# A change to a kernel

A Trainium2 kernel in Tile. Each change is traced through the code before it is run; then its result is given, and at the end why.

## The inputs

From the reference program:

~~~python
D_MODEL = 1024
BATCH = 1
SEQ = 256
DEPTH = 1
HEAD_DIM = 64
SWA_HEADS = 4
SWA_KV_HEADS = 2
SWA_WINDOW = 128
SWA_BLOCK = 128
MOBA_HEADS = 4
MOBA_BLOCK = 256
MOBA_TOPK = 3
MOBA_QCHUNK = 64
DN_HEADS = 4
DN_HEAD_DIM = 128
DN_CONV = 4
DN_CHUNK = 64
D_FF = 2816
FFN_CONV = 3
NORM_EPS = 1e-6
NEG_INF = -1e30
SWA_Q = SWA_HEADS * HEAD_DIM
SWA_KV = SWA_KV_HEADS * HEAD_DIM
MOBA_W = MOBA_HEADS * HEAD_DIM
DN_W = DN_HEADS * DN_HEAD_DIM
MIX_WIDTH = SWA_Q + MOBA_W + DN_W
IN_SPLIT_SIZES = (SWA_Q, SWA_KV, SWA_KV, MOBA_W, MOBA_W, MOBA_W, 3 * DN_W, DN_W, DN_HEADS, DN_HEADS)
IN_WIDTH = SWA_Q + 2 * SWA_KV + 3 * MOBA_W + 4 * DN_W + 2 * DN_HEADS
kernel_name = 'hybrid_swa_moba_gdn_block'
_drawn_inputs = setup_inputs
def setup_inputs(seed: int = 0) -> dict:
    key = jax.random.key(seed)
    ks = jax.random.split(key, 16)
    f32 = jnp.float32
    def nrm(k, shape, scale):
        return jax.random.normal(k, shape, f32) * scale
    dt = jnp.exp(jax.random.uniform(ks[6], (DEPTH, DN_HEADS), f32)
                 * (math.log(0.1) - math.log(0.001)) + math.log(0.001))
    return {
        'x': nrm(ks[0], (BATCH, SEQ, D_MODEL), 1.0),
        'mix_pre_norm': 1.0 + nrm(ks[1], (DEPTH, D_MODEL), 0.05),
        'w_in': nrm(ks[2], (DEPTH, D_MODEL, IN_WIDTH), D_MODEL ** -0.5),
        'swa_sinks': nrm(ks[3], (DEPTH, SWA_HEADS), 0.5),
        'dn_conv_w': nrm(ks[4], (DEPTH, DN_CONV, 3 * DN_W), DN_CONV ** -0.5),
        'dn_a_log': jnp.log(jax.random.uniform(ks[5], (DEPTH, DN_HEADS), f32, 1.0, 16.0)),
        'dn_dt_bias': dt + jnp.log(-jnp.expm1(-dt)),
        'dn_norm': 1.0 + nrm(ks[7], (DEPTH, DN_HEAD_DIM), 0.05),
        'w_out': nrm(ks[8], (DEPTH, MIX_WIDTH, D_MODEL), MIX_WIDTH ** -0.5),
        'mix_post_norm': 1.0 + nrm(ks[9], (DEPTH, D_MODEL), 0.05),
        'ffn_pre_norm': 1.0 + nrm(ks[10], (DEPTH, D_MODEL), 0.05),
        'w_up': nrm(ks[11], (DEPTH, D_MODEL, 2 * D_FF), D_MODEL ** -0.5),
        'ffn_conv_w': nrm(ks[12], (DEPTH, FFN_CONV, 2 * D_FF), FFN_CONV ** -0.5),
        'ffn_conv_b': nrm(ks[13], (DEPTH, 2 * D_FF), 0.02),
        'w_down': nrm(ks[14], (DEPTH, D_FF, D_MODEL), D_FF ** -0.5),
        'ffn_post_norm': 1.0 + nrm(ks[15], (DEPTH, D_MODEL), 0.05),
    }
def setup_inputs(seed=0):
    import zlib
    import numpy as np
    out = dict(_drawn_inputs(seed))
    spreads = {}
    factors = {'ffn_conv_b': 3.456}
    for name, (base, spread) in spreads.items():
        noise = np.random.default_rng([zlib.crc32(name.encode()), seed]).standard_normal(out[name].shape)
        drawn = base * np.exp(spread * noise) if base else spread * noise
        out[name] = __import__('jax').numpy.asarray(drawn.astype(out[name].dtype))
    for name, factor in factors.items():
        out[name] = (out[name] * factor).astype(out[name].dtype)
    return out
~~~

## The kernel

This version passes the check below.

~~~python
from contextlib import ExitStack
import concourse.bass as bass
import concourse.tile as tile
from concourse import mybir
from concourse._compat import with_exitstack
F32 = mybir.dt.float32
F32R = mybir.dt.float32r
I32 = mybir.dt.int32
AF = mybir.ActivationFunctionType
ALU = mybir.AluOpType
AX = mybir.AxisListType
P = 128
S = 256
NT = S // P
D = 1024
KT = D // P
H = 4
FF = 2816
NP = FF // P
EPS = 1e-6
BIG = 1e30
N_GDN = 12
N_ATT = 7
W_BVA = 392
PRM = 8 + 8 + 48 + 44 * 4
C_ID, C_U, C_MC, C_MS, C_LV = 0, 128, 256, 384, 512
C_AB = C_LV + 6 * 32
C_SL = C_AB + 512
C_W = C_SL + 4
HL = 5
@with_exitstack
def hybrid_block(ctx: ExitStack, tc, a):
    nc = tc.nc
    V, A, G, T = nc.vector, nc.scalar, nc.gpsimd, nc.tensor
    cp = ctx.enter_context(tc.tile_pool(name="cp", bufs=1))
    wp = ctx.enter_context(tc.tile_pool(name="wp", bufs=3))
    ps = ctx.enter_context(tc.tile_pool(name="ps", bufs=4, space=bass.MemoryType.PSUM))
    def mm(name):
        return ps.tile([P, 512], F32, tag="mm", name=name)
    def sm(name):
        return ps.tile([P, 512], F32, tag="sm", name=name)
    def v4(t):
        return t.rearrange("p (h c) -> p h c", h=H)
    def hs(t, h):
        return t[:, h * P:(h + 1) * P]
    def newton(pool, w, n, name):
        r = pool.tile([P, n], F32, tag=f"nr{n}", name=f"{name}_r")
        V.tensor_scalar(r.bitcast(I32), w.bitcast(I32), -0.5, 1597463007.0 - 2.0 ** 22 - 2.0 ** 31, ALU.mult, ALU.add)
        t = pool.tile([P, n], F32, tag=f"nt{n}", name=f"{name}_t")
        for _ in range(3):
            V.tensor_tensor(t, r, r, ALU.mult)
            V.tensor_tensor(t, t, w, ALU.mult)
            V.scalar_tensor_tensor(r, t, 1.5, r, ALU.subtract, ALU.mult)
        return r
    def rms_scale(pool, parts, name):
        w0 = pool.tile([P, 1], F32, tag="nw0", name=f"{name}_w0")
        V.tensor_scalar(w0, parts[0], -0.5 / D, -0.5 * EPS, ALU.mult, ALU.add)
        w = pool.tile([P, 1], F32, tag="nw", name=f"{name}_w")
        V.scalar_tensor_tensor(w, parts[1], -0.5 / D, w0, ALU.mult, ALU.add)
        s = pool.tile([P, 1], F32, tag="ns", name=f"{name}_s")
        A.activation(s, w, AF.Sqrt, scale=-2.0)
        r = pool.tile([P, 1], F32, tag="nr", name=f"{name}_r")
        V.reciprocal(r, s)
        t = pool.tile([P, 1], F32, tag="nt", name=f"{name}_t")
        V.tensor_scalar(t, r, r, w, ALU.mult, ALU.mult)
        V.scalar_tensor_tensor(r, t, 1.5, r, ALU.add, ALU.mult)
        return r
    def warm(pool, func, src, name):
        t = pool.tile([P, 1], F32, name=name)
        A.activation(t, src, func, scale=0.0)
    def two(pool, tag, name):
        return [pool.tile([P, 1], F32, tag=f"{tag}{j}", name=f"{name}{j}") for j in range(2)]
    def load_split(src, w, name, pool=None, bufs=HL):
        pool = pool or wp
        raw = pool.tile([P, 2048], F32, tag="raw", name=f"{name}_raw")
        nc.sync.dma_start(raw[:, :w] if len(src.shape) == 2 else
                          raw[:, :w].rearrange("p (k c) -> p k c", k=src.shape[1]), src)
        out = []
        step = w // 2 if w > 1024 else w
        for c in range(0, w, step):
            hi = pool.tile([P, 1024], F32R, tag="hi", bufs=bufs, name=f"{name}_hi{c}")
            lo = pool.tile([P, 1024], F32R, tag="lo", bufs=bufs, name=f"{name}_lo{c}")
            A.copy(hi[:, :step], raw[:, c:c + step])
            V.tensor_tensor(lo[:, :step], raw[:, c:c + step], hi[:, :step].bitcast(F32), ALU.subtract)
            out.append((hi, lo))
        return out
    def split_evac(hi, lo, src, scale=None):
        if scale is None:
            A.copy(hi, src)
            V.tensor_tensor(lo, src, hi.bitcast(F32), ALU.subtract)
        else:
            A.activation(hi, src, AF.Copy, scale=scale)
            V.scalar_tensor_tensor(lo, src, scale, hi.bitcast(F32), ALU.mult, ALU.subtract)
    cst = cp.tile([P, C_W], F32, name="cst")
    prm = cp.tile([P, PRM], F32, name="prm")
    row = cp.tile([P, 140], F32, name="row")
    xt = [cp.tile([P, D], F32, name=f"xt{n}") for n in range(NT)]
    nc.sync.dma_start(xt[0], a["x"][0:P, :])
    nc.scalar.dma_start(cst[:, 0:P], a["cst"][:, 0:P])
    nc.sync.dma_start(xt[1], a["x"][P:2 * P, :])
    nc.scalar.dma_start(row, a["row"].to_broadcast([P, 140]))
    nc.scalar.dma_start(prm, a["prm"])
    bias = cst[:, C_AB:C_AB + 512].rearrange("p (g c) -> p g c", g=2)
    qsc = cst[:, C_SL:C_SL + 4]
    ident = cst[:, C_ID:C_ID + P]
    umat = cst[:, C_U:C_U + P]
    w_pre1, w_pre2 = prm[:, 0:8], prm[:, 8:16]
    cw = prm[:, 16:64].rearrange("p (c w) -> p c w", w=4)
    fw = prm[:, 64:64 + 176].rearrange("p (c w) -> p c w", w=4)
    dnn, sinks, alog, dtb = row[:, 0:128], row[:, 128:132], row[:, 132:136], row[:, 136:140]
    hT_hi = cp.tile([P, KT, S], F32R, name="hT_hi")
    hT_lo = cp.tile([P, KT, S], F32R, name="hT_lo")
    mT_hi = cp.tile([P, KT, S], F32R, name="mT_hi")
    mT_lo = cp.tile([P, KT, S], F32R, name="mT_lo")
    def scale_transpose(pool, src, r, w, n, name):
        ts = slice(n * P, (n + 1) * P)
        xn = pool.tile([P, D], F32, tag="big", name=f"{name}_x{n}")
        for j in range(2):
            c = slice(j * 512, (j + 1) * 512)
            V.tensor_scalar(xn[:, c], src[:, c], r, None, ALU.mult)
            pt = sm(f"{name}_p{n}{j}")
            for q in range(4):
                T.transpose(hs(pt, q), xn[:, (4 * j + q) * P:(4 * j + q + 1) * P], ident)
            for q in range(4):
                k = 4 * j + q
                split_evac(hT_hi[:, k, ts], hT_lo[:, k, ts], hs(pt, q), w[:, k:k + 1])
    def passes(hi, lo, hhi, hlo):
        return ((hi, hhi), (hi, hlo), (lo, hhi))
    def proj_cm(pt, w):
        hi, lo = w
        i = 0
        for k in range(KT):
            for x, h in passes(hi, lo, hT_hi, hT_lo):
                T.matmul(pt[:, :S], x[:, k * P:(k + 1) * P], h[:, k, :], start=(i == 0), stop=(i == 3 * KT - 1))
                i += 1
    def proj_tm(pt, ws, n, wd):
        i = 0
        for k in range(KT):
            (hi, lo), c = ws[k // 2], k % 2 * wd
            for x, h in passes(hi, lo, hT_hi, hT_lo):
                T.matmul(pt[:, :wd], h[:, k, n * P:(n + 1) * P], x[:, c:c + wd],
                         start=(i == 0), stop=(i == 3 * KT - 1))
                i += 1
    with ExitStack() as mctx:
        mp = mctx.enter_context(tc.tile_pool(name="mp", bufs=1))
        kp = mctx.enter_context(tc.tile_pool(name="kp", bufs=2))
        for n in range(NT):
            sq = two(kp, "sq", f"n1_sq{n}")
            j0 = kp.tile([P, 512], F32, tag="jk", name=f"n1_j{n}0")
            A.activation(j0, xt[n][:, 0:512], AF.Square, accum_out=sq[0])
            j1 = kp.tile([P, 512], F32, tag="jk", name=f"n1_j{n}1")
            V.tensor_tensor_reduce(out=j1, in0=xt[n][:, 512:], in1=xt[n][:, 512:], scale=1.0, scalar=0.0,
                                   op0=ALU.mult, op1=ALU.add, accum_out=sq[1])
            scale_transpose(kp, xt[n], rms_scale(kp, sq, f"n1{n}"), w_pre1, n, "n1")
        va = mp.tile([P, NT, 384], F32, name="va")
        ba = mp.tile([P, NT, 8], F32, name="ba")
        ws = []
        for c0 in range(0, KT, 4):
            ws += load_split(a["wb"][:, c0:c0 + 4].rearrange("p k c -> p (k c)"), 4 * W_BVA, f"wb{c0}")
        nc.sync.dma_start(cst[:, P:], a["cst"][:, P:])
        for n in range(NT):
            pt = mm(f"pb{n}")
            proj_tm(pt, ws, n, W_BVA)
            V.tensor_copy(ba[:, n, :], pt[:, 384:392])
            A.copy(va[:, n, :], pt[:, :384])
        kT = mp.tile([P, H, S], F32, name="kT")
        qT = mp.tile([P, H, S], F32, name="qT")
        vT = mp.tile([P, H, S], F32, tag="vz", name="vT")
        def conv_tile(c, pt, dst):
            t = kp.tile([P, S], F32, tag="cv", name=f"cv{c}")
            A.activation(t, pt[:, :S], AF.Copy, scale=cw[:, c, 3:4])
            for s in range(1, 4):
                V.scalar_tensor_tensor(t[:, s:], pt[:, :S - s], cw[:, c, 3 - s:4 - s], t[:, s:],
                                       ALU.mult, ALU.add)
            th = kp.tile([P, S], F32, tag="th", name=f"th{c}")
            A.activation(th, t, AF.Tanh, scale=0.5)
            V.scalar_tensor_tensor(dst, th, 1.0, t, ALU.add, ALU.mult)
        def gdn_proj(c0):
            w = load_split(a["wg"][:, c0:c0 + 2].rearrange("p t c -> p (t c)"), 2048, f"wg{c0}")
            for j in range(2):
                c = c0 + j
                pt = mm(f"pg{c}")
                proj_cm(pt, w[j])
                conv_tile(c, pt, (kT, qT, vT)[c // 4][:, c % 4, :])
        gdn_proj(0)
        gdn_proj(2)
        ones = mp.tile([P, P], F32, name="ones")
        G.memset(ones, 1.0)
        ident_r = mp.tile([P, P], F32R, name="ident_r")
        G.tensor_copy(ident_r, ident)
        masks_r = mp.tile([P, 2, P], F32R, name="masks_r")
        G.tensor_copy(masks_r, cst[:, C_MC:C_MC + 2 * P].rearrange("p (m c) -> p m c", m=2))
        def gt(name, pool=kp):
            return pool.tile([P, NT, H], F32, name=name)
        y, th, beta, ab, ex = gt("g_y"), gt("g_th"), gt("g_beta", mp), gt("g_ab"), gt("g_ex")
        V.tensor_tensor(y, ba[:, :, 4:8], dtb.unsqueeze(1).to_broadcast([P, NT, H]), ALU.add)
        A.activation(th, ba[:, :, 0:4], AF.Tanh, scale=0.5)
        V.tensor_scalar(beta, th, 0.5, 0.5, ALU.mult, ALU.add)
        V.scalar_tensor_tensor(ab, y, -1.0, y, ALU.mult, ALU.min)
        A.activation(ex, ab, AF.Exp)
        ea = kp.tile([P, H], F32, name="g_ea")
        A.activation(ea, alog, AF.Exp)
        s1, s2, po = gt("g_s1"), gt("g_s2"), gt("g_po")
        V.tensor_scalar(s1, ex, 2.0, None, ALU.add)
        V.reciprocal(s1, s1)
        V.tensor_tensor(s1, ex, s1, ALU.mult)
        V.tensor_tensor(s2, s1, s1, ALU.mult)
        V.tensor_scalar(po, s2, 1.0 / 15, None, ALU.mult)
        for d in (13, 11, 9, 7, 5, 3):
            V.scalar_tensor_tensor(po, po, 1.0 / d, s2, ALU.add, ALU.mult)
        V.scalar_tensor_tensor(po, po, 1.0, s1, ALU.add, ALU.mult)
        V.tensor_scalar(y, y, 0.0, None, ALU.max)
        V.scalar_tensor_tensor(po, po, 2.0, y, ALU.mult, ALU.add)
        g = gt("g_g", mp)
        V.scalar_tensor_tensor(g, po, -1.0, ea.unsqueeze(1).to_broadcast([P, NT, H]), ALU.mult, ALU.mult)
        gb = mp.tile([P, NT, H, P], F32, tag="gb", name="gb")
        V.tensor_copy(gb, g.unsqueeze(3).to_broadcast([P, NT, H, P]))
        pc = sm("p_gc")
        g8 = g.rearrange("p n h -> p (n h)")
        T.matmul(pc[:, 0:8], umat, g8, start=True, stop=True)
        T.matmul(pc[:, 8:16], ones, g8, start=True, stop=True)
        gc = mp.tile([P, 2, NT, H], F32, name="gc")
        V.tensor_copy(gc.rearrange("p a n h -> p (a n h)"), pc[:, :16])
        ngc = gt("ngc", mp)
        V.tensor_scalar(ngc, gc[:, 0], -1.0, None, ALU.mult)
        kd_in = kp.tile([P, H], F32, name="kd_in")
        V.tensor_tensor(kd_in, gc[:, 1, 0], gc[:, 0, 0], ALU.subtract)
        kd_e = mp.tile([P, H], F32, name="kd_e")
        A.activation(kd_e, kd_in, AF.Exp)
        eg1 = mp.tile([P, H], F32, name="eg1")
        A.activation(eg1, gc[:, 0, 1], AF.Exp)
        DT = mp.tile([P, NT, H, P], F32, name="DT")
        L = mp.tile([P, NT * H, P], F32, tag="L", name="L")
        def decay(n, m):
            pg = sm(f"p_gr{n}{m}")
            T.matmul(pg, ident_r, masks_r[:, m:m + 1, :].to_broadcast([P, H, P]), start=True, stop=False)
            for h in range(H):
                T.matmul(hs(pg, h), gb[:, n, h, :], umat, start=False, stop=(h == H - 1))
            for h in range(H):
                if m:
                    A.activation(L[:, n * H + h, :], hs(pg, h), AF.Exp, bias=gc[:, 0, n, h:h + 1], scale=-1.0)
                else:
                    A.activation(DT[:, n, h, :], hs(pg, h), AF.Exp, bias=ngc[:, n, h:h + 1])
        for n in range(NT):
            decay(n, 1)
        ssk = mp.tile([P, NT * H], F32, name="ssk")
        kd = mp.tile([P, H, P], F32, name="kd")
        kb = mp.tile([P, H, P], F32, name="kb")
        pks = []
        for n in range(NT):
            pk = sm(f"p_kt{n}")
            pks.append(pk)
            for h in range(H):
                T.transpose(hs(pk, h), kT[:, h, n * P:(n + 1) * P], ident)
            for h in range(H):
                j = kp.tile([P, P], F32, tag="junk", name=f"jk{n}{h}")
                A.activation(j, hs(pk, h), AF.Square, accum_out=ssk[:, n * H + h:n * H + h + 1])
        rw = kp.tile([P, 8], F32, name="rk_w")
        V.tensor_scalar(rw, ssk, 0.5, 2 * EPS, ALU.mult, ALU.add)
        rk = newton(kp, rw, 8, "rk")
        bk = mp.tile([P, 8], F32, name="bk")
        V.tensor_tensor(bk, beta.rearrange("p n h -> p (n h)"), rk, ALU.mult)
        bp = mp.tile([P, 8], F32, name="bp")
        V.tensor_tensor(bp, bk, rk, ALU.mult)
        for n in range(NT):
            pG = sm(f"p_G{n}")
            for h in range(H):
                kk = kT[:, h, n * P:(n + 1) * P]
                T.matmul(hs(pG, h), kk, kk, start=True, stop=True)
            for h in range(H):
                s = n * H + h
                V.scalar_tensor_tensor(L[:, s, :], hs(pG, h), bp[:, s:s + 1], L[:, s, :], ALU.mult, ALU.mult)
        hb = mp.tile([P, 8], F32, name="hb")
        V.tensor_scalar(hb, bk, 0.5, None, ALU.mult)
        kbs = mp.tile([P, H], F32, name="kbs")
        V.scalar_tensor_tensor(kbs, bp[:, 4:8], -1.0, eg1, ALU.mult, ALU.mult)
        for h in range(H):
            A.activation(kd[:, h, :], hs(pks[0], h), AF.Copy, scale=kd_e[:, h:h + 1])
            A.activation(kb[:, h, :], hs(pks[1], h), AF.Copy, scale=kbs[:, h:h + 1])
        Ef = mp.tile([P, 8, P], F32, name="Ef")
        G.memset(Ef, 0.0)
        D64 = mp.tile([64, 8, 64], F32, name="D64")
        G.memset(D64, 0.0)
        lv = cst[:, C_LV:C_LV + 6 * 32].rearrange("p (m c) -> p m c", m=6)
        def lvb(i):
            return lv[:, i:i + 1, :].to_broadcast([P, 8, 32])
        def blk(tag, name, bufs=2):
            return kp.tile([P, 8, 32], F32, tag=tag, bufs=bufs, name=name)
        def c8(t):
            return t[:, :256].rearrange("p (s c) -> p s c", s=8)
        Q = [slice(32 * q, 32 * q + 32) for q in range(4)]
        Lc = blk("Lc", "Lc", 1)
        for q, sl in enumerate(Q):
            if q % 2:
                A.copy(Lc[sl], L[sl, :, sl])
            else:
                V.tensor_copy(Lc[sl], L[sl, :, sl])
        M0 = blk("Mb", "M0")
        V.tensor_tensor(M0, Lc, lvb(1), ALU.mult)
        Dc = blk("Dc", "Dc0")
        V.tensor_tensor(Dc, lvb(0), M0, ALU.subtract)
        Ec = blk("Ec", "Ec0", 1)
        V.transpose(Ec, Dc)
        for i in range(2, 6):
            M = blk("Mb", f"M{i}")
            V.tensor_tensor(M, Lc, lvb(i), ALU.mult)
            pY = sm(f"p_Y{i}")
            for s in range(8):
                for sl in Q:
                    T.matmul(pY[sl, s * 32:s * 32 + 32], M[sl, s, :], Ec[sl, s, :], start=True, stop=True)
            Y = blk("Yc", f"Y{i}", 1)
            A.copy(Y, c8(pY))
            pD = sm(f"p_D{i}")
            for s in range(8):
                for sl in Q:
                    T.matmul(pD[sl, s * 32:s * 32 + 32], Y[sl, s, :], Dc[sl, s, :], start=True, stop=True)
            Dn = blk("Dc", f"Dc{i}")
            V.tensor_tensor(Dn, Dc, c8(pD), ALU.subtract)
            Dc = Dn
            Ec = blk("Ec", f"Ec{i}", 1)
            V.transpose(Ec, Dc)
        pY = sm("p_Y32")
        for t in range(2):
            up, dn = Q[2 * t], Q[2 * t + 1]
            for s in range(8):
                T.matmul(pY[up, s * 32:s * 32 + 32], L[dn, s, up], Ec[dn, s, :], start=True, stop=True)
        Y = blk("Yc", "Y32", 1)
        V.tensor_copy(Y[Q[0]], c8(pY)[Q[0]])
        A.copy(Y[Q[2]], c8(pY)[Q[2]])
        for q, sl in enumerate(Q):
            if q < 2:
                V.tensor_copy(Ef[sl, :, sl], Ec[sl])
            else:
                A.copy(Ef[sl, :, sl], Ec[sl])
        for sl in Q[:2]:
            A.copy(D64[sl, :, sl], Dc[sl])
        pE = sm("p_E32")
        for t in range(2):
            up = Q[2 * t]
            for s in range(8):
                T.matmul(pE[up, s * 32:s * 32 + 32], Dc[up, s, :], Y[up, s, :], start=True, stop=True)
        for s in range(8):
            T.matmul(pE[32:64, s * 32:s * 32 + 32], Y[0:32, s, :], Dc[0:32, s, :], start=True, stop=True)
        pEv = c8(pE)
        V.tensor_scalar(Ef[64:96, :, 96:128], pEv[64:96], -1.0, None, ALU.mult)
        A.mul(D64[32:64, :, 0:32], pEv[32:64], -1.0)
        V.tensor_scalar(Ef[0:32, :, 32:64], pEv[0:32], -1.0, None, ALU.mult)
        pY = sm("p_Y64")
        for s in range(8):
            T.matmul(pY[0:64, s * 64:s * 64 + 64], L[64:128, s, 0:64], Ef[64:128, s, 64:128], start=True, stop=True)
        Y64 = mp.tile([64, 8, 64], F32, name="Y64")
        A.copy(Y64, pY[0:64].rearrange("p (s c) -> p s c", s=8))
        pE = sm("p_E64")
        for s in range(8):
            T.matmul(pE[0:64, s * 64:s * 64 + 64], D64[:, s, :], Y64[:, s, :], start=True, stop=True)
        A.mul(Ef[0:64, :, 64:128], pE[0:64].rearrange("p (s c) -> p s c", s=8), -1.0)
        gdn_proj(4)
        gdn_proj(6)
        gdn_proj(8)
        gdn_proj(10)
        for n in range(NT):
            decay(n, 0)
        AT = DT
        for n in range(NT):
            pA = sm(f"p_A{n}")
            for h in range(H):
                ts = slice(n * P, (n + 1) * P)
                T.matmul(hs(pA, h), kT[:, h, ts], qT[:, h, ts], start=True, stop=True)
            V.tensor_tensor(AT[:, n], v4(pA), DT[:, n], ALU.mult)
        q2 = kp.tile([P, H, S], F32, tag="big", name="q2")
        A.activation(q2, qT, AF.Square)
        pq = sm("p_qq")
        for n in range(NT):
            for h in range(H):
                s = n * H + h
                T.matmul(pq[:, s:s + 1], q2[:, h, n * P:(n + 1) * P], ones[:, 0:1], start=True, stop=True)
        ssq = mp.tile([P, 8], F32, name="ssq_q")
        V.tensor_scalar(ssq, pq[:, :8], 4 * EPS, 64.0 * EPS, ALU.add, ALU.mult)
        pg = sm("p_grow")
        for h in range(H):
            T.matmul(hs(pg, h), gb[:, 1, h, :], umat, start=True, stop=True)
        qd = mp.tile([P, H, P], F32, name="qd")
        A.activation(qd.rearrange("p h c -> p (h c)"), pg, AF.Exp)
        V.tensor_tensor(qd, qd, qT[:, :, P:2 * P], ALU.mult)
        R = mp.tile([P, NT, H, P], F32, name="R")
        for n in range(NT):
            pv = sm(f"p_vt{n}")
            for h in range(H):
                T.transpose(hs(pv, h), vT[:, h, n * P:(n + 1) * P], ident)
            for h in range(H):
                s = n * H + h
                A.activation(R[:, n, h, :], hs(pv, h), AF.Copy, scale=hb[:, s:s + 1])
        Yt = mp.tile([P, NT, H, P], F32, tag="gb", name="Yt")
        ws_ = mp.tile([P, 2, H, P], F32, tag="L", name="w1St")
        w1, St = ws_[:, 0], ws_[:, 1]
        py = sm("p_y0")
        for h in range(H):
            T.matmul(hs(py, h), Ef[:, h, :], R[:, 0, h, :], start=True, stop=True)
        A.copy(Yt[:, 0], v4(py))
        pw = sm("p_w1")
        for h in range(H):
            T.matmul(hs(pw, h), kb[:, h, :], Ef[:, H + h, :], start=True, stop=True)
        A.copy(w1, v4(pw))
        pS = sm("p_S")
        for h in range(H):
            T.matmul(hs(pS, h), kd[:, h, :], Yt[:, 0, h, :], start=True, stop=True)
        A.copy(St, v4(pS))
        py = sm("p_y1")
        for h in range(H):
            T.matmul(hs(py, h), Ef[:, H + h, :], R[:, 1, h, :], start=True, stop=False)
            T.matmul(hs(py, h), w1[:, h, :], St[:, h, :], start=False, stop=True)
        A.copy(Yt[:, 1], v4(py))
        zg = mp.tile([P, NT, H, P], F32, tag="vz", name="zg")
        dn5 = mp.tile([P, P], F32, name="dn5")
        G.tensor_scalar(dn5, dnn, 0.5, None, ALU.mult)
        ws = []
        for c0 in (0, 4):
            ws += load_split(a["wz"][:, c0:c0 + 4].rearrange("p k c -> p (k c)"), 2048, f"wz{c0}")
        for n in range(NT):
            pz = mm(f"pz{n}")
            proj_tm(pz, ws, n, 512)
            zt = kp.tile([P, 512], F32, tag="jk", name=f"zt{n}")
            A.activation(zt, pz, AF.Tanh, scale=0.5)
            V.scalar_tensor_tensor(zt, zt, 1.0, pz, ALU.add, ALU.mult)
            V.tensor_tensor(zg[:, n], v4(zt), dn5.unsqueeze(1).to_broadcast([P, H, P]), ALU.mult)
        sso = mp.tile([P, 8], F32, name="sso")
        for n in range(NT):
            po_ = sm(f"p_o{n}")
            for h in range(H):
                if n:
                    T.matmul(hs(po_, h), qd[:, h, :], St[:, h, :], start=True, stop=False)
                T.matmul(hs(po_, h), AT[:, n, h, :], Yt[:, n, h, :], start=(n == 0), stop=True)
            for h in range(H):
                s = n * H + h
                j = kp.tile([P, P], F32, tag="junk", name=f"jo{s}")
                A.activation(j, hs(po_, h), AF.Square, accum_out=sso[:, s:s + 1])
            fv = kp.tile([P, H], F32, tag="fv", name=f"fv{n}")
            V.scalar_tensor_tensor(fv, sso[:, n * H:n * H + H], 0.5 / P, ssq[:, n * H:n * H + H], ALU.mult, ALU.add)
            f = newton(kp, fv, H, f"f{n}")
            for h in range(H):
                V.scalar_tensor_tensor(zg[:, n, h, :], hs(po_, h), f[:, h:h + 1], zg[:, n, h, :], ALU.mult, ALU.mult)
        for h in range(H):
            pt = sm(f"p_ot{h}")
            for n in range(NT):
                T.transpose(hs(pt, n), zg[:, n, h, :], ident)
            split_evac(mT_hi[:, 4 + h, :], mT_lo[:, 4 + h, :], pt[:, :S])
        aT = mp.tile([P, N_ATT, S], F32, name="aT")
        for c0 in range(0, N_ATT, 2):
            nj = min(2, N_ATT - c0)
            w = load_split(a["wa"][:, c0:c0 + nj].rearrange("p t c -> p (t c)"), nj * D, f"wa{c0}")
            for j in range(nj):
                c = c0 + j
                pt = mm(f"pa{c}")
                proj_cm(pt, w[j])
                if c in (0, 1, 3, 4):
                    i = c if c < 2 else c - 1
                    A.activation(aT[:, c, :], pt[:, :S], AF.Copy, scale=qsc[:, i:i + 1])
                else:
                    A.copy(aT[:, c, :], pt[:, :S])
        nsk = mp.tile([P, H], F32, name="nsk")
        G.tensor_scalar(nsk, sinks, -1.0, None, ALU.mult)
        for grp in range(2):
            pr = kp.tile([P, H, 384], F32, tag="pr", name=f"pr{grp}", bufs=1)
            nm = kp.tile([P, H, 2], F32, tag="nm", name=f"nm{grp}")
            den = kp.tile([P, H, 2], F32, tag="den", name=f"den{grp}")
            def qk(h):
                if grp == 0:
                    return h % 2, 2, 64 * (h // 2)
                return 3 + h // 2, 5 + h // 2, 64 * (h % 2)
            for h in range(H):
                qi, ki, r = qk(h)
                pt = sm(f"ps{grp}{h}")
                T.matmul(pt[:, 0:128], aT[r:r + 64, qi, 0:128], aT[r:r + 64, ki, 0:128], start=True, stop=True)
                T.matmul(pt[:, 128:384], aT[r:r + 64, qi, 128:256], aT[r:r + 64, ki, 0:256], start=True, stop=True)
                b = bias[:, grp, :]
                for n, (o0, o1, b0) in enumerate(((0, 128, 128), (128, 384, 0))):
                    V.tensor_tensor_reduce(out=pr[:, h, o0:o1], in0=pt[:, o0:o1], in1=b[:, b0:256],
                                           scale=2.0 ** -(2 * h + 1 + grp),
                                           scalar=(nsk[:, h:h + 1] if grp == 0 else BIG), op0=ALU.add, op1=ALU.min,
                                           accum_out=nm[:, h, n:n + 1])
                    A.activation(pr[:, h, o0:o1], pr[:, h, o0:o1], AF.Exp, bias=nm[:, h, n:n + 1],
                                 scale=-1.0, accum_out=den[:, h, n:n + 1])
            if grp == 0:
                es = kp.tile([P, H, 2], F32, name="es")
                V.tensor_tensor(es, nm, sinks.unsqueeze(2).to_broadcast([P, H, 2]), ALU.add)
                A.activation(es, es, AF.Exp)
                V.tensor_tensor(den, den, es, ALU.add)
            V.reciprocal(den, den)
            for h in range(H):
                V.tensor_scalar(pr[:, h, 0:128], pr[:, h, 0:128], den[:, h, 0:1], None, ALU.mult)
                V.tensor_scalar(pr[:, h, 128:384], pr[:, h, 128:384], den[:, h, 1:2], None, ALU.mult)
            for hp in range(2):
                pv = sm(f"pv{grp}{hp}")
                for hh in range(2):
                    h = 2 * hp + hh
                    pp = sm(f"pp{grp}{h}")
                    T.transpose(pp[:, 0:128], pr[:, h, 0:128], ident)
                    T.transpose(pp[:, 128:256], pr[:, h, 128:256], ident)
                    T.transpose(pp[:, 256:384], pr[:, h, 256:384], ident)
                    pT = kp.tile([P, 384], F32, tag="pT", name=f"pT{grp}{h}")
                    if hh:
                        V.tensor_copy(pT, pp[:, :384])
                    else:
                        A.copy(pT, pp[:, :384])
                    vc = (h // 2) * 64 if grp == 0 else 128 + h * 64
                    o = slice(64 * hh, 64 * hh + 64)
                    T.matmul(pv[o, 0:256], va[:, 0, vc:vc + 64], pT[:, 0:256], start=True, stop=False)
                    T.matmul(pv[o, 128:256], va[:, 1, vc:vc + 64], pT[:, 256:384], start=False, stop=True)
                kt = 2 * grp + hp
                split_evac(mT_hi[:, kt, :], mT_lo[:, kt, :], pv[:, :S])
    fp = ctx.enter_context(tc.tile_pool(name="fp", bufs=1))
    fk = ctx.enter_context(tc.tile_pool(name="fk", bufs=2))
    wq = ctx.enter_context(tc.tile_pool(name="wq", bufs=2))
    wrow = fp.tile([P, 2, D], F32, name="wrow")
    nc.scalar.dma_start(wrow, a["post"].to_broadcast([P, 2, D]))
    def down_acc(acc, w, m, n, j, first, last):
        ms, c = slice(n * P, (n + 1) * P), slice(j * 512, (j + 1) * 512)
        for i, (x, y) in enumerate(passes(*w, *m)):
            T.matmul(acc[n][j], y[:, ms], x[:, c], start=(first and i == 0), stop=(last and i == 2))
    warm(fk, AF.Sqrt, den[:, H - 1, 1:2], "warm0")
    pm = [[mm(f"pm{n}{j}") for j in range(2)] for n in range(NT)]
    ko = [4, 5, 6, 7, 0, 1, 2, 3]
    wo = {}
    for c0 in ko[::2]:
        ts = load_split(a["wo"][:, c0:c0 + 2].rearrange("p k c -> p (k c)"), 2048, f"wo{c0}")
        for k, w in zip((c0, c0 + 1), ts):
            wo[k] = w
            if c0 >= 4:
                for n in range(NT):
                    for j in range(2):
                        down_acc(pm, w, (mT_hi[:, k, :], mT_lo[:, k, :]), n, j, k == 4, False)
    for n in range(NT):
        for j in range(2):
            for k in ko[4:]:
                down_acc(pm, wo[k], (mT_hi[:, k, :], mT_lo[:, k, :]), n, j, False, k == ko[-1])
    def post_norm(pt, res, n, wr, name, dst, after):
        sq = two(fk, "sq", f"{name}sq{n}")
        for j in range(2):
            c = slice(j * 512, (j + 1) * 512)
            jk = fk.tile([P, 512], F32, tag="jk", name=f"{name}jk{n}{j}")
            A.activation(jk, pt[j], AF.Square, accum_out=sq[j])
            V.tensor_tensor(dst[:, c], pt[j], wr[:, c], ALU.mult)
        r = rms_scale(fk, sq, f"{name}{n}")
        for j in range(2):
            c = slice(j * 512, (j + 1) * 512)
            V.scalar_tensor_tensor(dst[:, c], dst[:, c], r, res[:, c], ALU.mult, ALU.add)
            after(j, c)
    x2 = [fp.tile([P, D], F32, name=f"x2{n}") for n in range(NT)]
    for n in range(NT):
        sq2 = two(fk, "sr", f"n2_sq{n}")
        def square(j, c):
            jk = fk.tile([P, 512], F32, tag="jk", name=f"n2_j{n}{j}")
            A.activation(jk, x2[n][:, c], AF.Square, accum_out=sq2[j])
        post_norm(pm[n], xt[n], n, wrow[:, 0], "m", x2[n], square)
        r2 = rms_scale(fk, sq2, f"n2{n}")
        if n:
            warm(fk, AF.Gelu_apprx_tanh, r2, "warm1")
        scale_transpose(fk, x2[n], r2, w_pre2, n, "n2")
    gT = []
    def up_pair(i):
        w = load_split(a["wu"][i], 2048, f"wu{i}", None if i else wq, HL if i else 3)
        us = []
        for j in range(2):
            c = 2 * i + j
            pt = sm(f"pu{c}")
            proj_cm(pt, w[j])
            t = fk.tile([P, S], F32, tag=f"u{j}", name=f"u{c}")
            A.activation(t, pt[:, :S], AF.Identity, scale=fw[:, c, 2:3], bias=fw[:, c, 3:4])
            for s in range(1, 3):
                V.scalar_tensor_tensor(t[:, s:], pt[:, :S - s], fw[:, c, 2 - s:3 - s], t[:, s:], ALU.mult, ALU.add)
            us.append(t)
        ge = fk.tile([P, S], F32, tag="ge", name=f"ge{i}")
        A.activation(ge, us[0], AF.Gelu_apprx_tanh)
        V.tensor_tensor(ge, ge, us[1], ALU.mult)
        ghi = fk.tile([P, S], F32R, tag="ghi", name=f"ghi{i}", bufs=4)
        glo = fk.tile([P, S], F32R, tag="glo", name=f"glo{i}", bufs=4)
        split_evac(ghi, glo, ge)
        gT.append((ghi, glo))
    py = [[mm(f"py{n}{j}") for j in range(2)] for n in range(NT)]
    wd = []
    def down(i, ns=range(NT), js=range(2)):
        if i == len(wd):
            wd.extend(load_split(a["wd"][:, i:i + 2].rearrange("p k c -> p (k c)"), 2048, f"wd{i}", wq, 3))
        for n in ns:
            for j in js:
                down_acc(py, wd[i], gT[i], n, j, i == 0, i == NP - 1)
    for i in range(NP):
        up_pair(i)
        if 0 < i < NP - 1:
            down(i - 1)
    warm(fk, AF.Sqrt, gT[-1][0][:, 0:1].bitcast(F32), "warm2")
    for n in range(NT):
        for j in range(2):
            for i in (NP - 2, NP - 1):
                down(i, [n], [j])
    for n in range(NT):
        ot = fk.tile([P, D], F32, tag="big", name=f"ot{n}")
        def store(j, c):
            nc.sync.dma_start(a["out"][n * P:(n + 1) * P, c], ot[:, c])
        post_norm(py[n], x2[n], n, wrow[:, 1], "f", ot, store)
def _pack(inp):
    import numpy as np
    g = {k: np.asarray(v) for k, v in inp.items()}
    f = np.float32
    def cm(w, cols):
        t = w[:, cols].reshape(KT, P, -1, P)
        return np.ascontiguousarray(t.transpose(1, 2, 0, 3).reshape(P, -1, D))
    def tm(w):
        return np.ascontiguousarray(w.reshape(-1, P, w.shape[1]).transpose(1, 0, 2))
    def pp(v):
        return v.reshape(-1, P).T
    w = g["w_in"][0]
    o = {}
    ar = np.arange
    qkv = 1280
    o["wg"] = cm(w, np.concatenate([ar(qkv + 512, qkv + 1024), ar(qkv, qkv + 512), ar(qkv + 1024, qkv + 1536)]))
    hd = [ar(64 * h, 64 * h + 64) for h in range(4)]
    o["wa"] = cm(w, np.concatenate([hd[0], hd[2], hd[1], hd[3], ar(256, 384), ar(512, 768), ar(768, 1024)]))
    o["wb"] = tm(w[:, np.concatenate([ar(384, 512), ar(1024, 1280), ar(3328, 3336)])])
    o["wz"] = tm(w[:, 2816:3328])
    o["wo"] = tm(g["w_out"][0])
    o["wd"] = tm(g["w_down"][0])
    order = np.stack([ar(22), ar(22, 44)], 1).reshape(-1)
    cols = (order[:, None] * P + ar(P)).reshape(-1)
    o["wu"] = np.ascontiguousarray(cm(g["w_up"][0], cols).reshape(P, NP, 2 * D).transpose(1, 0, 2))
    cwt = g["dn_conv_w"][0]
    cwt = np.concatenate([cwt[:, 512:1024], cwt[:, :512], cwt[:, 1024:]], 1).reshape(4, 12, P).transpose(2, 1, 0)
    fwt = np.concatenate([g["ffn_conv_w"][0], g["ffn_conv_b"]], 0)[:, cols].reshape(4, 44, P).transpose(2, 1, 0)
    o["prm"] = np.ascontiguousarray(np.concatenate(
        [pp(g["mix_pre_norm"][0]), pp(g["ffn_pre_norm"][0]), cwt.reshape(P, -1), fwt.reshape(P, -1)], 1))
    o["row"] = np.concatenate([g["dn_norm"], g["swa_sinks"], g["dn_a_log"], g["dn_dt_bias"]], 1)
    o["post"] = np.ascontiguousarray(np.stack([g["mix_post_norm"][0], g["ffn_post_norm"][0]])[None])
    o["x"] = np.ascontiguousarray(g["x"][0])
    i, j = np.meshgrid(ar(P), ar(P), indexing="ij")
    r, c = np.meshgrid(ar(P) % 32, ar(32), indexing="ij")
    lv = [r == c] + [(r // (2 * b) == c // (2 * b)) & (r % (2 * b) >= b) & (c % (2 * b) < b) for b in (1, 2, 4, 8, 16)]
    prev, diag = i + P - j, np.where(j <= i, i - j, BIG)
    bias = [np.where(j > i, prev, BIG), diag, prev, diag]
    qsc = np.array([[-0.125 * 2.0 ** e for e in r] for r in ((1, 3, 2, 6), (5, 7, 4, 8))]).repeat(64, 0)
    masks = [i == j, i <= j, (i > j) * -BIG, (i <= j) * BIG]
    o["cst"] = np.concatenate(masks + lv + bias + [qsc], 1).astype(f)
    return o
def kernel(**inputs):
    import concourse.bacc as _bacc
    from concourse.bass_utils import run_bass_kernel_spmd as _run
    arrays = _pack(inputs)
    nc = _bacc.Bacc("TRN2", target_bir_lowering=False, num_devices=1)
    a = {n: nc.dram_tensor(n, v.shape, mybir.dt.from_np(v.dtype), kind="ExternalInput").ap() for n, v in arrays.items()}
    a["out"] = nc.dram_tensor("out", (S, D), F32, kind="ExternalOutput").ap()
    with tile.TileContext(nc) as tc:
        hybrid_block(tc, a)
    r = _run(nc, [arrays], core_ids=[0])
    return r.results[0]["out"].reshape(1, S, D)
~~~

## The check

Each version is built for the chip and then run in the instruction-level simulator with its race detector on. The run must end, and the outputs must be finite and agree with the reference within bounds. A version can fail by a data race, a semaphore race, a deadlock, NaN or inf, wrong values, a read of memory that it has not written, or a refusal by the build. The simulator fills memory that was never written with NaN and refuses most reads of bytes that still belong to an earlier tile. Tile gives a tile its slot at its first write; tiles of one tag take their slots in the order in which the code first writes them, while other ready work may be reordered; a deadlock over slots is found when the kernel is built.

## Change 1, to the kernel above

~~~diff
--- before.py
+++ after.py
@@ -28,6 +28,8 @@
 C_SL = C_AB + 512
 C_W = C_SL + 4
 HL = 5
+CH_M = 512
+CH_F = 256
 @with_exitstack
 def hybrid_block(ctx: ExitStack, tc, a):
     nc = tc.nc
@@ -70,7 +72,7 @@
         A.activation(t, src, func, scale=0.0)
     def two(pool, tag, name):
         return [pool.tile([P, 1], F32, tag=f"{tag}{j}", name=f"{name}{j}") for j in range(2)]
-    def load_split(src, w, name, pool=None, bufs=HL):
+    def load_split(src, w, name, pool=None, bufs=HL, chunk=1024):
         pool = pool or wp
         raw = pool.tile([P, 2048], F32, tag="raw", name=f"{name}_raw")
         nc.sync.dma_start(raw[:, :w] if len(src.shape) == 2 else
@@ -80,8 +82,10 @@
         for c in range(0, w, step):
             hi = pool.tile([P, 1024], F32R, tag="hi", bufs=bufs, name=f"{name}_hi{c}")
             lo = pool.tile([P, 1024], F32R, tag="lo", bufs=bufs, name=f"{name}_lo{c}")
-            A.copy(hi[:, :step], raw[:, c:c + step])
-            V.tensor_tensor(lo[:, :step], raw[:, c:c + step], hi[:, :step].bitcast(F32), ALU.subtract)
+            for b in range(0, step, chunk):
+                e = min(b + chunk, step)
+                A.copy(hi[:, b:e], raw[:, c + b:c + e])
+                V.tensor_tensor(lo[:, b:e], raw[:, c + b:c + e], hi[:, b:e].bitcast(F32), ALU.subtract)
             out.append((hi, lo))
         return out
     def split_evac(hi, lo, src, scale=None):
@@ -95,11 +99,12 @@
     prm = cp.tile([P, PRM], F32, name="prm")
     row = cp.tile([P, 140], F32, name="row")
     xt = [cp.tile([P, D], F32, name=f"xt{n}") for n in range(NT)]
-    nc.sync.dma_start(xt[0], a["x"][0:P, :])
-    nc.scalar.dma_start(cst[:, 0:P], a["cst"][:, 0:P])
-    nc.sync.dma_start(xt[1], a["x"][P:2 * P, :])
-    nc.scalar.dma_start(row, a["row"].to_broadcast([P, 140]))
-    nc.scalar.dma_start(prm, a["prm"])
+    zero = cp.tile([P, 1], F32, name="zero")
+    G.memset(zero, 0.0)
+    warm(cp, AF.Sqrt, zero, "warm_s")
+    for n in range(NT):
+        nc.sync.dma_start(xt[n], a["x"][n * P:(n + 1) * P, :])
+    nc.sync.dma_start(cst[:, 0:P], a["cst"][:, 0:P])
     bias = cst[:, C_AB:C_AB + 512].rearrange("p (g c) -> p g c", g=2)
     qsc = cst[:, C_SL:C_SL + 4]
     ident = cst[:, C_ID:C_ID + P]
@@ -156,8 +161,11 @@
         ba = mp.tile([P, NT, 8], F32, name="ba")
         ws = []
         for c0 in range(0, KT, 4):
-            ws += load_split(a["wb"][:, c0:c0 + 4].rearrange("p k c -> p (k c)"), 4 * W_BVA, f"wb{c0}")
+            if c0 == 4:
+                nc.sync.dma_start(prm, a["prm"])
+            ws += load_split(a["wb"][:, c0:c0 + 4].rearrange("p k c -> p (k c)"), 4 * W_BVA, f"wb{c0}", chunk=CH_M)
         nc.sync.dma_start(cst[:, P:], a["cst"][:, P:])
+        nc.sync.dma_start(row, a["row"].to_broadcast([P, 140]))
         for n in range(NT):
             pt = mm(f"pb{n}")
             proj_tm(pt, ws, n, W_BVA)
@@ -176,7 +184,7 @@
             A.activation(th, t, AF.Tanh, scale=0.5)
             V.scalar_tensor_tensor(dst, th, 1.0, t, ALU.add, ALU.mult)
         def gdn_proj(c0):
-            w = load_split(a["wg"][:, c0:c0 + 2].rearrange("p t c -> p (t c)"), 2048, f"wg{c0}")
+            w = load_split(a["wg"][:, c0:c0 + 2].rearrange("p t c -> p (t c)"), 2048, f"wg{c0}", chunk=CH_M)
             for j in range(2):
                 c = c0 + j
                 pt = mm(f"pg{c}")
@@ -415,7 +423,7 @@
         G.tensor_scalar(dn5, dnn, 0.5, None, ALU.mult)
         ws = []
         for c0 in (0, 4):
-            ws += load_split(a["wz"][:, c0:c0 + 4].rearrange("p k c -> p (k c)"), 2048, f"wz{c0}")
+            ws += load_split(a["wz"][:, c0:c0 + 4].rearrange("p k c -> p (k c)"), 2048, f"wz{c0}", chunk=CH_M)
         for n in range(NT):
             pz = mm(f"pz{n}")
             proj_tm(pz, ws, n, 512)
@@ -447,7 +455,7 @@
         aT = mp.tile([P, N_ATT, S], F32, name="aT")
         for c0 in range(0, N_ATT, 2):
             nj = min(2, N_ATT - c0)
-            w = load_split(a["wa"][:, c0:c0 + nj].rearrange("p t c -> p (t c)"), nj * D, f"wa{c0}")
+            w = load_split(a["wa"][:, c0:c0 + nj].rearrange("p t c -> p (t c)"), nj * D, f"wa{c0}", chunk=CH_M)
             for j in range(nj):
                 c = c0 + j
                 pt = mm(f"pa{c}")
@@ -512,7 +520,7 @@
     fk = ctx.enter_context(tc.tile_pool(name="fk", bufs=2))
     wq = ctx.enter_context(tc.tile_pool(name="wq", bufs=2))
     wrow = fp.tile([P, 2, D], F32, name="wrow")
-    nc.scalar.dma_start(wrow, a["post"].to_broadcast([P, 2, D]))
+    nc.sync.dma_start(wrow, a["post"].to_broadcast([P, 2, D]))
     def down_acc(acc, w, m, n, j, first, last):
         ms, c = slice(n * P, (n + 1) * P), slice(j * 512, (j + 1) * 512)
         for i, (x, y) in enumerate(passes(*w, *m)):
@@ -522,7 +530,7 @@
     ko = [4, 5, 6, 7, 0, 1, 2, 3]
     wo = {}
     for c0 in ko[::2]:
-        ts = load_split(a["wo"][:, c0:c0 + 2].rearrange("p k c -> p (k c)"), 2048, f"wo{c0}")
+        ts = load_split(a["wo"][:, c0:c0 + 2].rearrange("p k c -> p (k c)"), 2048, f"wo{c0}", chunk=CH_M)
         for k, w in zip((c0, c0 + 1), ts):
             wo[k] = w
             if c0 >= 4:
@@ -558,7 +566,7 @@
         scale_transpose(fk, x2[n], r2, w_pre2, n, "n2")
     gT = []
     def up_pair(i):
-        w = load_split(a["wu"][i], 2048, f"wu{i}", None if i else wq, HL if i else 3)
+        w = load_split(a["wu"][i], 2048, f"wu{i}", None if i else wq, HL if i else 3, CH_F if i < 3 else 1024)
         us = []
         for j in range(2):
             c = 2 * i + j
@@ -580,7 +588,7 @@
     wd = []
     def down(i, ns=range(NT), js=range(2)):
         if i == len(wd):
-            wd.extend(load_split(a["wd"][:, i:i + 2].rearrange("p k c -> p (k c)"), 2048, f"wd{i}", wq, 3))
+            wd.extend(load_split(a["wd"][:, i:i + 2].rearrange("p k c -> p (k c)"), 2048, f"wd{i}", wq, 3, 1024 if i else CH_F))
         for n in ns:
             for j in js:
                 down_acc(py, wd[i], gT[i], n, j, i == 0, i == NP - 1)
~~~

### Trace

1. The diff in its own order.
   - New constants `CH_M = 512`, `CH_F = 256`.
   - `load_split` gains `chunk=1024`; its one `A.copy` and one `V.tensor_tensor` per hi/lo pair become a loop over columns of tags `hi`, `lo` and `raw`.
   - Preamble: new `zero` [128,1] in `cp`, a Pool memset, a `warm` call making another [128,1] in `cp`. The `xt` loads and `cst[:, 0:P]` go on sync. The loads of `row` and `prm` leave this place.
   - `wb` loop: `prm` is loaded when `c0 == 4`; `chunk=CH_M`; `row` is loaded after `cst[:, P:]`.
   - `wg`, `wz`, `wa`, `wo`: `chunk=CH_M`.
   - `wrow` load: scalar queue to sync queue.
   - `wu`: `CH_F` for i < 3, else 1024. `wd`: `CH_F` for the first load, else 1024.

2. Chunk arithmetic. For `wb`, w = 4 * 392 = 1568 and step = 784. With chunk 512, b = 0 gives 0:512 and b = 512 gives 512:784 through `min(b + chunk, step)`. Source columns for c = 784 are 784:1296 and 1296:1568, ending exactly at w. `wg` has w = 2048, step 1024: 0:512, 512:1024. The last `wa` trip has nj = 1, w = 1024, so `w > 1024` is false and step = 1024: one pair, two chunks. `wu` at i = 0 makes four chunks of 256; at i = 3 it makes one of 1024. Every column is written once, and the `lo` chunk reads the same `hi` columns just copied.

3. Could splitting writes disturb slots? Both tiles still take their slot at their first write, hi then lo, in the same tile order, and the number of tiles per tag is unchanged at bufs 5 or 3. The later matmuls read after all chunks in program order, so the tracker orders them. Nothing new waits on a later release.

4. Positional arguments: `load_split(a["wu"][i], 2048, f"wu{i}", None if i else wq, HL if i else 3, CH_F if i < 3 else 1024)` maps to src, w, name, pool, bufs, chunk. For `wd`, `wq, 3, 1024 if i else CH_F` maps likewise. Both match.

5. The new warm-up. `G.memset(zero, 0.0)` writes SBUF, which Pool may do. `A.activation(t, src, func, scale=0.0)` then reads `zero` after that memset, and sqrt(0) = 0 is finite. `warm` is defined above the preamble, so the name resolves. The result tile is read by nobody, as in the other warm-ups. Two 1-column tiles are small growth.

6. `xt` and `cst[:, 0:P]`: the first n1 trip reads `xt[0]` for squares and `ident` for transposes. Both writes are recorded above the loop, so each reader has an earlier writer. `cst[:, 0:P]` covers C_ID only; `umat` at columns 128:256 is first used at `p_gc`, after `cst[:, P:]` is loaded. That closes.

7. `row` moved down. Who reads `dtb`, `alog`, `dnn`, `sinks` first? `V.tensor_tensor(y, ba[:, :, 4:8], dtb...)` comes after `gdn_proj(2)`, `A.activation(ea, alog, AF.Exp)` shortly after it, and `dnn` and `sinks` much later. The load now stands before the `pb` loop, above all of them.

8. `prm` moved down. Its views are `w_pre1, w_pre2 = prm[:, 0:8], prm[:, 8:16]`, `cw` and `fw`. `cw` is first read in `conv_tile`, from `gdn_proj(0)`, after the `wb` loop; `w_pre2` and `fw` are read in the second half. Is `w_pre1` also later than the `wb` loop? The n1 loop ends each trip with `scale_transpose(kp, xt[n], rms_scale(kp, sq, f"n1{n}"), w_pre1, n, "n1")`, and that loop stands before `va`, `ba`, `ws = []` and the `for c0 in range(0, KT, 4)` loop. The new load is inside that later loop, on its second trip.

9. Following the read by hand: n = 0, j = 0, q = 0 gives k = 0, and the call is `split_evac(hT_hi[:, 0, 0:128], hT_lo[:, 0, 0:128], hs(pt, 0), prm[:, 0:1])`. That issues `A.activation(hi, src, AF.Copy, scale=scale)` and `V.scalar_tensor_tensor(lo, src, scale, ...)`, both taking `prm[:, 0:1]` as a [P,1] scalar. At that point in program order no instruction has written any byte of `prm`. Across n = 0, 1 and k = 0..7 there are 32 such reads, and all precede the DMA.

10. Could reordering put the DMA first? Dependencies are recorded in program order: against a later write, these reads form write-after-read, so the DMA must wait for the readers. An early DMA issue is therefore not permitted, and on any schedule the reads find unwritten bytes. `prm` has no second writer: the old `nc.scalar.dma_start(prm, a["prm"])` is deleted and `zero` is a different tile. In addition the tile gets its slot only at its first write, which is this late DMA. So the access is a read of a tile that has not been written.

11. Remaining: `wrow` on sync is written before `post_norm` reads it, and the change of queue keeps its recorded write. The broadcast source is the same. `chunk` writes land only in SBUF, so no PSUM bank is involved.

12. Weighing. The chunking, warm-up, `row` and `wrow` moves hold. The `prm` move is certain to fail on every schedule: the first norm's scale reads `prm[:, 0:8]` before its only load. If the bytes were consumed they would be NaN and spread through `hT_hi`, but the unwritten read comes before any such value. The forecast is a failure by reading memory never written.

Verdict before the run: it reads memory that it has not written, or goes out of bounds (chance of passing: 2 in 100).

### Result

The version read memory that it had not written, or went out of bounds.

~~~text
RuntimeError: Attempt to read data for sbuf tensor prm_65 (id: 7) accessed memory that's uninitialized
~~~

## Trying a fix

Steps 8 to 10 found this fault: the message's `prm_65` is the tile `prm`, whose `w_pre1` columns the n1 loop reads before its only load. A repair must put that load above the n1 loop; after `cst[:, 0:P]` on sync keeps the change's queue choice.

~~~diff
--- before.py
+++ after.py
@@ -106,4 +106,5 @@
         nc.sync.dma_start(xt[n], a["x"][n * P:(n + 1) * P, :])
     nc.sync.dma_start(cst[:, 0:P], a["cst"][:, 0:P])
+    nc.sync.dma_start(prm, a["prm"])
     bias = cst[:, C_AB:C_AB + 512].rearrange("p (g c) -> p g c", g=2)
     qsc = cst[:, C_SL:C_SL + 4]
@@ -162,6 +163,4 @@
         ws = []
         for c0 in range(0, KT, 4):
-            if c0 == 4:
-                nc.sync.dma_start(prm, a["prm"])
             ws += load_split(a["wb"][:, c0:c0 + 4].rearrange("p k c -> p (k c)"), 4 * W_BVA, f"wb{c0}", chunk=CH_M)
         nc.sync.dma_start(cst[:, P:], a["cst"][:, P:])
~~~

The load of `prm` now precedes every reader in program order, so each `w_pre1` read waits for it. No tile or byte is added. `row` and `cst[:, P:]` are still loaded before their first readers, and the chunks cover every column. What remains is a fault that the first one hid; that risk is small. Chance of passing: 93 in 100.

The patched version passed the check.

The pass confirms that the moved load is enough for the n1 loop's reads; the patched version was not run on a chip. The patch cures the fault, since the data is now written before it is read. It gives up the change's placing of the `prm` load behind the first `wb` load. Loading only `prm[:, 0:8]` early, with the rest left late, is another place to mend, which was not run. Nor must the load stand above the whole n1 loop, as was said before the run: it need only stand before the first `scale_transpose` call in program order. No run tested the change's other hunks alone.

## Why change 1 failed

The rule that decides the case is in the check: a version can fail by a read of memory that it has not written. A load written later in the code cannot serve a read that stands before it. Before the change, the preamble load of `prm` on the scalar queue stood above the n1 loop and protected these reads.

A chip would be harmed too (not run). The order is in the code, so the norm weights would be whatever bytes SBUF held before the DMA landed.

The trace in hindsight. The forecast was right. Step 8 decided it by placing the n1 loop before the `wb` loop, and step 9 followed the view into both instructions of `split_evac`. The count of 32 reads holds: two n, eight k, two instructions. The chunk ends 784 and 1568 in step 2 also hold. The patched version keeps the chunking, the warm-up, the `row` move and the `wrow` queue change, so steps 2 to 7 and 11 agree with its pass. Step 10's claim that the DMA must wait for the readers rests on Tile's recorded write-after-read order; the message does not show the schedule.

To carry over. When a load is moved later, list every view made from its tile and find the first reader of each: here `cw`, `w_pre2` and `fw` were read late enough, while `w_pre1` was read in the loop before the new load.
